# A change to a kernel

A Trainium2 kernel in raw Bass. Each change is traced through the code before it is run; then its result is given, and at the end why.

## The inputs

From the reference program:

~~~python
D_MODEL = 2048
BATCH = 1
SEQ = 256
DEPTH = 1
CHUNK = 64
LEFT_CHUNKS = 8
BAND = LEFT_CHUNKS + 1
MIX_WIDTH = D_MODEL
ATTN_WIDTH = MIX_WIDTH // 2
POOL_WIDTH = MIX_WIDTH - ATTN_WIDTH
HEAD_DIM = 128
N_HEADS = ATTN_WIDTH // HEAD_DIM
REL_CLIP = 128
POOL_WINDOWS = (2, 4, 8, 16)
N_POOL_GROUPS = len(POOL_WINDOWS)
POOL_GROUP = POOL_WIDTH // N_POOL_GROUPS
IN_WIDTH = 3 * ATTN_WIDTH + POOL_WIDTH
D_FF = 5632
CONV_WIDTH = 3
NORM_EPS = 1e-6
DEPTH_2 = 2
Q_BLOCK = 128
N_A = DEPTH_2 // 2
N_B = DEPTH_2 - N_A
RWKV_HEAD = 64
RWKV_HEADS = D_MODEL // RWKV_HEAD
DECAY_LORA = max(32, int(round(1.8 * D_MODEL ** 0.5 / 32)) * 32)
AAA_LORA = max(32, int(round(1.8 * D_MODEL ** 0.5 / 32)) * 32)
GN_EPS = 64e-5
DIFF_HEADS = D_MODEL // 256
DIFF_HEAD_DIM = D_MODEL // DIFF_HEADS // 2
SUBLN_EPS = 1e-5
DEEPNORM_ALPHA = (2.0 * DEPTH_2) ** 0.25
DEEPNORM_BETA = (8.0 * DEPTH_2) ** -0.25
LN_EPS = 1e-5
_drawn_inputs = setup_inputs
def setup_inputs(seed=0):
    out = dict(first_inputs(seed))
    for name, value in second_inputs(seed + 1).items():
        if name != "x":
            out[name + "_2"] = value
    return out
def setup_inputs(seed=0):
    import zlib
    import numpy as np
    out = dict(_drawn_inputs(seed))
    spreads = {}
    factors = {'pre_mix_g': 2.82,
     'rel_bias': 3.571,
     'pool_scale': 2.963,
     'post_mix_g': 2.988,
     'pre_ffn_g': 3.003,
     'conv_b': 5.853,
     'post_ffn_g': 4.209,
     'a_w1_2': 60.31,
     'a_w2_2': 58.872,
     'a_k_k_2': 200.0,
     'a_k_a_2': 4.022,
     'a_gn_g_2': 50.032,
     'a_gn_b_2': 200.0,
     'b_subln_g_2': 8.0,
     'ln_b_2': 3.824}
    for name, (base, spread) in spreads.items():
        noise = np.random.default_rng([zlib.crc32(name.encode()), seed]).standard_normal(out[name].shape)
        drawn = base * np.exp(spread * noise) if base else spread * noise
        out[name] = __import__('jax').numpy.asarray(drawn.astype(out[name].dtype))
    for name, factor in factors.items():
        out[name] = (out[name] * factor).astype(out[name].dtype)
    return out
~~~

## The kernel

This version passes the check below. Parts that the changes do not touch are left out, as marked.

~~~python
import math
from contextlib import ExitStack
import numpy as np
import concourse.bass as bass
from concourse import mybir
F32 = mybir.dt.float32
F32R = mybir.dt.float32r
ALU = mybir.AluOpType
ACT = mybir.ActivationFunctionType
AX = mybir.AxisListType
ds = bass.ds
P = 128
T = 256
D = 2048
KD = D // P
# ... lines 16 to 20 left out
NCH = T // CHUNK
# ... lines 22 to 66 left out
    seen = [(t // CHUNK) <= (x // CHUNK) for x in q]
# ... lines 68 to 77 left out
KU = 4
UNIT_COLS = 256
RAW = 8
# ... lines 81 to 84 left out
    def __call__(self, sem, k=1, what=""):
# ... lines 86 to 91 left out
    def total(self, sem, what=""):
# ... lines 93 to 114 left out
def program(nc, h):
    root = ExitStack()
    sems = {}
    def sem(name):
        sems[name] = root.enter_context(nc.semaphore(name))
        return sems[name]
    def sb(scope, name, shape, dt=F32):
        return scope.enter_context(nc.sbuf_tensor(name, shape, dt))
    def dram(name, shape):
        return nc.dram_tensor(name, shape, F32, kind="Internal").ap()
    with root:
# ... lines 126 to 139 left out
        with ExitStack() as same_place:
            WLO = sb(same_place, "w_lo", [P, RAW, KU, UNIT_COLS], F32R)
        RAWW = sb(root, "raw_w", [P, RAW, KU, UNIT_COLS])
        WHI = sb(root, "w_hi", [P, SPL, KU, UNIT_COLS], F32R)
        X = sb(root, "x", [P, KD, T])
# ... lines 145 to 185 left out
        V = X
        with ExitStack() as s1:
# ... lines 188 to 191 left out
            with ExitStack() as s2:
# ... lines 193 to 199 left out
                with ExitStack() as s3:
                    HTP = sb(s3, "xs_pair", [P, 2, T])
                    DEC = sb(s3, "decay", [P, 2, NCH, CHUNK + 1])
                    with ExitStack() as s4:
                        TB = sb(s4, "inverse_blocks", [P, 2, 4, CHUNK])
                        S = sb(s4, "wkv_s", [P, 4, CHUNK])
                        BONR = sb(s4, "bonus_rows", [P, T])
# ... lines 207 to 214 left out
            with ExitStack() as s2:
# ... lines 216 to 218 left out
                BON = sb(s2, "bonus", [P, KD, T])
# ... lines 220 to 250 left out
            sb(s1, "place_of_o", [P, KD, T])
            L5 = (sb(s1, "ln_sq_5", [P, 2, 4, T]), sb(s1, "ln_mean_5", [P, T]), sb(s1, "ln_var_5", [P, T]), sb(s1, "ln_rstd_5", [P, T]))
        BANKS = root.enter_context(nc.psum_tensor("acc", [P, 4, 2 * T], F32))
        ACC = [BANKS[:, i, :] for i in range(4)]
        AUX = [root.enter_context(nc.psum_tensor(f"aux{i}", [P, 512], F32)) for i in range(4)]
        loaded, const_in = sem("params_loaded"), sem("consts_loaded")
        x_in = [sem(f"x_loaded{q}") for q in range(4)]
        side = sem("side_loaded")
        pool_w_in, pool_mix_ready = sem("pool_w_loaded"), sem("pool_mix_ready")
        landed = [sem(f"raw_landed{i}") for i in range(RAW)]
        hi_made = sem("hi_made")
        lo_made = sem("lo_made")
        unit_done = sem("unit_done")
        acc_free = sem("acc_free")
        low_half = sem("low_half_copied")
        z_ready, conv_done = sem("z_scaled"), sem("conv_done")
        g_ready = sem("silu_g_ready")
        sq_ready, sq_free, y_scaled = sem("sq_ready"), sem("sq_free"), sem("y_by_gain")
        y_sum = sem("column_sums")
        y_part, part_out = sem("partial_sums"), sem("partial_sums_copied")
        var_ready, rstd_ready = sem("var_ready"), sem("rstd_ready")
        normed = sem("normed")
        nh_made = sem("operand_hi_made")
        operand = sem("operand_ready")
        dstep, gstep = sem("dve_step"), sem("pool_step")
        rc_turned, rc_ready, bias_ready = sem("rstd_turned"), sem("rstd_columns_ready"), sem("bias_ready")
        scored, sc_read = sem("scored"), sem("scores_read")
        maxed, expd, probs = sem("maxed"), sem("exp_done"), sem("probs_ready")
        turned, pt_ready = sem("probs_turned"), sem("probs_t_ready")
        pv_done, pv_hi = sem("pv_done"), sem("pv_hi")
        mixed, mixed_hi = sem("pool_mixed"), sem("pool_mixed_hi")
        mix_ready = sem("mix_ready")
        pooled = sem("pooled")
        gelu_done = sem("gelu_done")
        gated, gated_hi, gated_ready = sem("gated"), sem("gated_hi"), sem("gated_ready")
        x_ready = sem("x_ready")
        stored = sem("stored")
        lora_in, xw_ready = sem("lora_loaded"), sem("xw_quarters")
# ... lines 289 to 295 stand in the diff
        kk_norm, kk_ready, kk_wide = sem("kk_norm"), sem("kk_ready"), sem("kk_wide")
        l_ready, ones_ready, decays = sem("log_decay"), sem("decay_ones"), sem("decays_ready")
        rk_ready, bonus_sum = sem("rk_product"), sem("bonus_sum")
        tile_done = sem("tile_prepared")
        lt_done, lt_ready = sem("lt_done"), sem("lt_ready")
        lt_stored = [sem("lt_stored_even"), sem("lt_stored_odd")]
        inv_in, inv_init = sem("lt_loaded"), sem("inverse_started")
        inverted, t_stored = sem("inverted"), sem("inverse_stored")
        prep_done, tok_done = sem("pairs_done"), sem("tok_turned")
        pairs_read, rest_out, tok_out = sem("pairs_read"), sem("output_pairs_read"), sem("tok_ready")
        t_loaded = [sem("t_loaded_even"), sem("t_loaded_odd")]
        t_zero, cross_zero, s_read = sem("t_zeroed"), sem("cross_zeroed"), sem("wkv_s_read")
        v_done, vc_ready, w_done, ws_ready = sem("v_tok_turned"), sem("v_tok_ready"), sem("wkv_w_done"), sem("wkv_xw_ready")
        x_done, xs_ready, u_done, us_ready = sem("wkv_x_done"), sem("wkv_x_ready"), sem("wkv_u_done"), sem("wkv_u_ready")
        s_done, s_ready = sem("wkv_s_done"), sem("wkv_s_ready")
        y_done, y_out = sem("wkv_y_done"), sem("wkv_y_out")
        gn_sq, gn_sq_sum, gn_read = sem("gn_squares"), sem("gn_sq_sum"), sem("gn_sums_read")
        gn_var, gn_rstd = sem("gn_var"), sem("gn_rstd")
        gn_stored, gn_loaded, gn_wide = sem("gn_rows_stored"), sem("gn_wide_loaded"), sem("gn_rstd_wide")
        gn_out, gn_gated, gn_hi, gn_ready = sem("gn_out"), sem("gn_gated"), sem("gn_hi"), sem("gn_ready")
        xm_ready = sem("ln_over_spread")
        xc_ready, xn_ready = sem("ln_centred"), sem("ln_scaled")
        dist_in, lam_prod, lam_sum, lam_exp = sem("dist_loaded"), sem("lam_products"), sem("lam_sum"), sem("lam_exp")
        d_scored, d_read, d_max, d_exp, d_probs = sem("diff_scored"), sem("diff_scores_read"), sem("diff_maxed"), sem("diff_exp"), sem("diff_probs")
        d_turned, d_pt, d_pv, o_out = sem("diff_turned"), sem("diff_probs_t"), sem("diff_pv"), sem("diff_o")
        o_sum, o_var, o_rstd, o_wide = sem("o_sum"), sem("o_var"), sem("o_rstd"), sem("o_rstd_wide")
        o_scaled, o_gated, o_hi, o_ready = sem("o_scaled"), sem("o_gated"), sem("o_hi"), sem("o_ready")
        FIRST_TILES = 2 * KD - 4 + KD + 2 * KF + 3 * KD
        ALL_TILES = FIRST_TILES + 4 * KD
        block = root.enter_context(nc.Block())
        w_in = h["w_in"][0]
        w_up, w_down = h["w_up"][0], h["w_down"][0]
        GROUPS = [(0, 16), (16, 16), (32, 12)]
        W1S = RAWW[:, 0:3, :, :].rearrange("p a b c -> p (a b c)").rearrange("p (w k n) -> p w k n", w=2, k=KD)
        W2S = RAWW[0:LORA + 1, 4:8, :, :].rearrange("p a b c -> p (a b c)").rearrange("p (w n) -> p w n", w=2)
        H = CHUNK // 2
        UNITS = 8 * (8 + 4 + 4)
        for _, tiles in GROUPS:
            UNITS += 8 * (tiles // 2 + 4)
        OPERANDS = 4 + 8 + 8 + 4
        WOVEN = [(0, B3, R), (2, A3, V), (3, B3, G4)]
        NW = 32 * len(WOVEN)
        def slot_of(n):
            return (n if n < 8 else n + 4 if n < 16 else n + 8) % RAW
        def prep_at(f):
            return 20 + 9 * f // 4
        def pair_at(s_, p):
            return (4, 36)[s_ - 1] + 7 * p // 2
        PREP = {prep_at(f): f for f in range(KD)}
        PAIRS = {pair_at(s_, p): (s_, p) for s_ in (1, 2) for p in range(8)}
        INVERSE_FROM, INVERSE_OVER = 69, 20
        def inverse_steps(n):
            done = [min(max(0, x - INVERSE_FROM), INVERSE_OVER) * (H - 1) // INVERSE_OVER for x in (n, n + 1)]
            return range(*done)
        SCORES_AT = [12, 13, 20, 21, 28, 29, 33, 33]
        MAX_AT = [15, 16, 23, 24, 31, 32, 35, 35]
        NORM_AT = [16, 17, 24, 25, 32, 33, 36, 36]
        TURNS_AT = [16, 17, 24, 25, 32, 33, 35, 35]
        PAIR_AT = [7, 11, 15, 19, 23, 27, 31, 34]
        MIX_AT = [1, 2, 4, 5, 7, 8, 10, 11]
        DEPTH_W_O = (2, 3, 0, 1)
        def heads_at(n, table, later=0):
            return [h_ for h_, at_ in enumerate(table) if at_ + later == n]
        def diff_steps(n, first, per=4, over=8):
            return [h_ for h_ in range(over) if first + per * h_ == n]
        WIDE_AT = [38, 41, 44, 47, 55, 57, 59, 61]
        GATE_AT = [42, 46, 50, 54, 59, 61, 65, 68]
        BEFORE_Q = ALL_TILES + 2 * KD + 8
# ... lines 364 to 370 stand in the diff
        STEPS = [(g, c) for g in range(4) for c in range(NCH)]
        def part(x, h, f, c):
            return x[64 * h:64 * h + 64, f, c * CHUNK:(c + 1) * CHUNK]
        @block.sync
        def _(sp):
            seen = Counts(sp)
            def weights(iters, at, ku=KU, kt0=0, by_depth=0):
                if by_depth:
                    for n in range(8):
                        w, col = at(0, n % 2)
                        sp.wait_ge(unit_done, seen(unit_done))
                        sp.dma_start(RAWW[:, n, :, :], w.rearrange("(k p) n -> p k n", p=P)[:, n // 2 * ku:(n // 2 + 1) * ku, ds(col, UNIT_COLS)])\
                          .then_inc(landed[n], 16)
                    iters -= 1
                if not iters:
                    return
                with seen.loop(iters, {unit_done: RAW}) as i:
                    for b in range(2):
                        w, col = at(i, b)
                        col = col + by_depth
                        wk = w.rearrange("(k p) n -> p k n", p=P)
                        for q in range(4):
                            u = 4 * b + q
                            sp.wait_ge(unit_done, seen(unit_done))
                            sp.dma_start(RAWW[:, u, 0:ku, :],
                                         wk[:, kt0 + q * ku:kt0 + (q + 1) * ku, ds(col, UNIT_COLS)])\
                              .then_inc(landed[u], 16)
            sp.dma_start(PV[:, :], h["params"]).then_inc(loaded, 16)
            for q in range(4):
                sp.dma_start(X[:, 4 * q:4 * q + 4, :], h["x_t"][4 * q * P:4 * (q + 1) * P].rearrange("(k p) t -> p k t", p=P))\
                  .then_inc(x_in[q], 16)
            sp.dma_start(CF[:, 0:NFIX], h["consts"][:, 0:NFIX]).then_inc(const_in, 16)
            sp.dma_start(CF[:, NFIX:], h["consts"][:, CCOL["tri"]:CCOL["expand"]]).then_inc(const_in, 16)
            weights(2, lambda i, b: (w_in, i * 512 + (3 * HALF + b * 256)), by_depth=512)
            sp.wait_ge(operand, 4)
            band0 = CCOL["band"]
            for dst, src in ((INVC[:, :, :], h["consts"][:, CCOL["invcount"]:CCOL["invcount"] + 4 * T].rearrange("p (g t) -> p g t", g=4)),
# ... lines 408 to 414 left out
            def unit_rows(n, w, q, col):
                sp.wait_ge(unit_done, seen(unit_done))
                sp.dma_start(RAWW[:, n % 8, :, :], w.rearrange("(k p) n -> p k n", p=P)[:, q * KU:(q + 1) * KU, col:col + UNIT_COLS])\
                  .then_inc(landed[n % 8], 16)
# ... lines 419 to 429 left out
            def load_t(n):
                g, c = STEPS[n]
# ... lines 432 to 437 left out
                          .then_inc(t_loaded[m], 16)
            def store_lt(f):
                sp.wait_ge(lt_ready, f + 1)
                dst = lt_dram[8 * f:8 * f + 8].rearrange("(c h) b s t -> h b s c t", h=2)
                for hh in range(2):
                    for b in range(2):
                        at = 64 * hh + H * b
                        sp.dma_start(dst[hh, b], (XS, US)[f % 2][at:at + H, :, H * b:H * b + H]).then_inc(lt_stored[f % 2], 16)
            def woven_weights(n):
                s_, i, b, q = WOVEN[n // 32][0], n % 32 // 8, n // 4 % 2, n % 4
                if 12 <= n < 16:
                    sp.wait_ge(low_done, 2)
                elif 20 <= n < 24:
                    sp.wait_ge(lora_done, KD)
                else:
                    sp.wait_ge(unit_done, RAW + UNITS + (n - 4 if 8 <= n < 24 else n - 8) + 1)
                wk = h["a_w_in_2"][0, s_].rearrange("(k p) n -> p k n", p=P)
                sp.dma_start(RAWW[:, slot_of(n), :, :], wk[:, q * KU:(q + 1) * KU, i * 512 + b * 256:i * 512 + b * 256 + UNIT_COLS])\
                  .then_inc(landed[slot_of(n)], 16)
            def lora_weights_1():
                sp.wait_ge(unit_done, RAW + UNITS + 4)
                for w, n in enumerate(("a_w1_2", "a_a1_2")):
                    sp.dma_start(W1S[:, w, :, :], h[n][0].rearrange("(k p) n -> p k n", p=P)).then_inc(lora_in, 16)
            def lora_weights_2():
                sp.wait_ge(unit_done, RAW + UNITS + 12)
                for w, n in enumerate(("a_w2_2", "a_a2_2")):
                    sp.dma_start(W2S[0:LORA, w, :], h[n][0]).then_inc(lora_in, 16)
                sp.dma_start(W2S[LORA:LORA + 1, :, :], h["lora_bias"]).then_inc(lora_in, 16)
            for n in range(NW):
                if n == 8:
                    lora_weights_1()
                if n == 16:
                    lora_weights_2()
                woven_weights(n)
                if n - 17 in PREP:
                    store_lt(PREP[n - 17])
                if n == 71:
# ... lines 475 to 480 stand in the diff
            sp.wait_ge(t_zero, 1)
# ... lines 482 to 493 stand in the diff
                sp.wait_ge(gn_stored, 16 * (g + 1))
                rows = g_dram[g].rearrange("(i r) t -> r i t", r=32)
                if g:
# ... lines 497 to 506 stand in the diff
            sp.wait_ge(bon_done, KD)
            sp.dma_start(X[:, :, :], x_dram).then_inc(x_back, 16)
            weights(3, lambda i, b: (h["a_w_out_2"][0], i * 512 + 512 + b * 256))
            sp.wait_ge(gn_ready, KD)
            sp.dma_start(DIST[:, :, :], h["consts"][:, CCOL["dist"]:CCOL["dist"] + 2 * T].rearrange("p (q t) -> p q t", q=2))\
                .then_inc(dist_in, 16)
            weights(4, lambda i, b: (h["w_k_shared_2"], i * 512 + b * 256), by_depth=512)
            for i in range(4):
                weights(1, lambda i_, b: (h["w_v_shared_2"], i * 512 + b * 256), by_depth=512)
            weights(8, lambda i, b: (h["b_w_qg_2"][0], i * 512 + b * 256))
            weights(4, lambda i, b: (h["b_w_out_2"][0], i * 512 + b * 256), by_depth=512)
            out = h["out"].rearrange("(k p) t -> p k t", p=P)
            for q in range(4):
                sp.wait_ge(xn_ready, 8 + 2 * (q + 1))
                sp.dma_start(out[:, 4 * q:4 * q + 4, :], X[:, 4 * q:4 * q + 4, :]).then_inc(stored, 16)
            sp.wait_ge(stored, 64)
        @block.gpsimd
        def _(pool):
            seen = Counts(pool)
            pool.sem_inc(unit_done, RAW)
            pool.sem_inc(acc_free, 4)
            pool.sem_inc(sq_free, 2)
            pool.memset(LOW[LORA:LORA + 1, :, :], 1.0).then_inc(low_one, 1)
            pool.wait_ge(low_one, 1)
            def link(ins):
                ins.then_inc(gstep, 1)
                pool.wait_ge(gstep, seen(gstep))
            pool.wait_ge(z_ready, 4)
            src, dst, first = U, PA, 0
            for n, w in enumerate(POOL_WINDOWS):
                r = w // 2
                link(pool.tensor_tensor(dst[:, first:, r:], src[:, first:, r:], src[:, first:, 0:T - r], ALU.add))
                link(pool.tensor_copy(dst[:, first:, 0:r], src[:, first:, 0:r]))
                src, dst, first = dst, (PB if dst is PA else PA), first + 2
            pool.wait_ge(side, 3 * 16)
            for g in range(4):
                W = (PA, PB)[g % 2][:, 2 * g:2 * g + 2, :]
                link(pool.tensor_tensor(W, W, INVC[:, g:g + 1, :].broadcast_to([P, 2, T]), ALU.mult))
                pool.tensor_tensor(W, W, U[:, 2 * g:2 * g + 2, :], ALU.subtract).then_inc(pooled, 1)
            for n in range(8):
                for q in range(2):
                    b = pool.tensor_tensor(BIAS[:, n, q, :], TOEP[:, n, (1 - q) * P:(1 - q) * P + T], BAND[:, q, :], ALU.add)
                b.then_inc(bias_ready, 1)
            pool.wait_ge(operand, OPERANDS)
            pool.memset(DEC[:, :, :, 0:1], 1.0).then_inc(ones_ready, 1)
            pool.wait_ge(unit_done, RAW + UNITS + 64)
            link(pool.memset(TT[:, :, :, :], 0.0))
            pool.memset(TT[:, :, :, :].rearrange("p b s t -> p b (s t)")[:, :, 0:H * H:H + 1], 1.0).then_inc(inv_init, 1)
            pool.wait_ge(tile_done, KD)
            pool.memset(TB[:, :, :, :], 0.0).then_inc(t_zero, 1)
            pool.wait_ge(unit_done, RAW + UNITS + NW)
# ... lines 558 to 563 stand in the diff
                y2 = BET[:, 2 * p_:2 * p_ + 2, :]
                pool.tensor_tensor(y2, y2, G4[:, 2 * p_:2 * p_ + 2, :], ALU.mult).then_inc(gn_gated, 1)
        @block.tensor
        def _(pe):
            seen = Counts(pe)
            def unit(op, b, q, slot, ku=KU):
                if q == 0:
                    pe.wait_ge(acc_free, seen(acc_free, 2))
                for k in range(ku):
                    kt = q * ku + k
                    first, last = kt == 0, kt == 4 * ku - 1
                    for f in range(2):
                        pe.matmul(ACC[2 * b + f], WHI[:, q, k, f * P:(f + 1) * P], op[:, kt, :, :].rearrange("p h t -> p (h t)"),
                                  start=first, stop=False)
                    for f in range(2):
                        mm = pe.matmul(ACC[2 * b + f][:, 0:T], WLO[:, slot, k, f * P:(f + 1) * P], op[:, kt, 0, :], start=False, stop=last)
                mm.then_inc(unit_done, 1)
            def pairs_of(sem_):
                base = seen(sem_, 8) - 8
                return [(sem_, base + p_ + 1) for p_ in range(8)]
            def first_body(op, gates, after={}, depth=(0, 1, 2, 3)):
                for x, q in enumerate(depth):
                    halves_of = [(0, 0), (0, 1), (1, 0), (1, 1)] if x < 3 else [(0, 0), (1, 0), (0, 1), (1, 1)]
                    for pr, b in halves_of:
                        if b == 0:
                            pe.wait_ge(*gates[2 * x + pr])
                        if pr == 0:
                            pe.wait_ge(lo_made, seen(lo_made))
                        if x + pr == 0:
                            pe.wait_ge(acc_free, seen(acc_free, 2))
                        for k in (2 * pr, 2 * pr + 1):
                            kt, first, last = 4 * q + k, x + k == 0, x + k == 6
                            for f in range(2):
                                pe.matmul(ACC[2 * b + f], WHI[:, (2 * x + b) % 4, k, f * P:(f + 1) * P],
                                          op[:, kt, :, :].rearrange("p h t -> p (h t)"), start=first, stop=False)
                            for f in range(2):
                                mm = pe.matmul(ACC[2 * b + f][:, 0:T], WLO[:, 2 * x + b, k, f * P:(f + 1) * P], op[:, kt, 0, :],
                                               start=False, stop=last)
# ... lines 602 to 605 left out
            def gemm(iters, op, gates, ku=KU, side=None, first=None):
# ... lines 607 to 693 left out
            def pv(n):
# ... lines 695 to 698 left out
                elif n < 7:
# ... lines 700 to 768 left out
            def expand(bank, rows, f):
                for h_ in range(2):
                    mm = pe.matmul(bank[64 * h_:64 * h_ + 64, :], IDENT[0:32, 2 * f + h_:2 * f + h_ + 1].broadcast_to([32, CHUNK]), rows,
                                   start=True, stop=True)
                return mm
            def expand_of_four(bank, rows, f):
                at = 32 * (f % 4)
                for h_ in range(2):
                    r = at + 2 * (f // 4) + h_
                    mm = pe.matmul(bank[64 * h_:64 * h_ + 64, :], IDENT[at:at + 32, r:r + 1].broadcast_to([32, CHUNK]),
                                   rows[at:at + 32, :], start=True, stop=True)
                return mm
            def kk_expand(f):
# ... lines 782 to 786 left out
                expand_of_four(AUX[f % 2 * 2][:, 0:T], INVR, f).then_inc(kk_wide, 1)
# ... lines 788 to 798 left out
                if n % 32 < 4:
                    pe.wait_ge(*gates[n // 32][n % 4])
                pe.wait_ge(lo_made, seen(lo_made))
                unit(WOVEN[n // 32][1], n // 4 % 2, n % 4, slot_of(n))
                if n == 7:
                    lora_first()
                if n in (9, 11, 13, 15):
                    four_head_sums(AUX[2], (n - 9) // 2, kk_sq, kk_summed)
                if n == 15:
                    lora_second()
                if n in PREP:
                    kk_expand(PREP[n])
                if n - 7 in PREP and PREP[n - 7] % 4 == 3:
                    four_head_sums(AUX[3], PREP[n - 7] // 4, rk_ready, bonus_sum)
                if n - 8 in PREP:
                    lt_product(PREP[n - 8])
            pe.wait_ge(acc_free, seen.total(acc_free) + 4)
            pe.wait_ge(rows_out, 1)
            def halves(bank, n, lhs, rhs, start, stop):
                for i in range(4):
                    for h_ in range(2):
                        mm = pe.matmul(bank[64 * h_:64 * h_ + 64, i * n:(i + 1) * n], lhs(h_, i), rhs(h_, i),
                                       start=(start and i == 0), stop=(stop and i == 3))
                return mm
            def stacked(x):
                return lambda h_, i: x[64 * h_:64 * h_ + 64, i, :]
            def at(x, n):
                g, c = STEPS[n]
                return lambda h_, i: part(x, h_, 4 * g + i, c)
            def pairs(n):
                g, c = STEPS[n]
                rho_kappa = lambda h_, i: RK[64 * h_:64 * h_ + 64, :, 4 * g + i, c * CHUNK:(c + 1) * CHUNK]
                if n:
                    pe.wait_ge(rest_out, n)
                halves(ACC[0], P, at(K, n), rho_kappa, True, True)
                halves(ACC[1], P, at(BET, n), rho_kappa, True, True).then_inc(prep_done, 1)
            def turns(n):
                one = lambda h_, i: IDENT[64 * h_:64 * h_ + 64, 64 * h_:64 * h_ + 64]
# ... lines 837 to 853 stand in the diff
                    mm = pe.matmul(bank[32 * i:32 * i + 32, :], HEADSEL[:, 30:62], GSQ[:, i, :], start=True, stop=True)
                mm.then_inc(gn_sq_sum, 1)
            def last_rows_wide():
                pe.wait_ge(gn_rstd, 4)
                for i in range(4):
                    for h_ in range(2):
                        r = 32 * i + h_
                        mm = pe.matmul(AUX[i][64 * h_:64 * h_ + 64, 0:T],
                                       IDENT[32 * i:32 * i + 32, r:r + 1].broadcast_to([32, CHUNK]), GROWS[32 * i:32 * i + 32, 1, :],
                                       start=True, stop=True)
                    if i % 2:
                        mm.then_inc(gn_wide, 1)
            def step(n):
                g, c = STEPS[n]
                m = n % 2
                sm = lambda k: stacked(small(m, k))
                inverse = stacked(TB[:, m, :, :])
                y = ACC[3][:, 0:T]
                pe.wait_ge(pairs_read, n + 1)
                pe.wait_ge(vc_ready, n + 1)
                mm = halves(AUX[0], CHUNK, sm(AKK), sm(VTOK4), True, c == 0)
                if c > 0:
                    pe.wait_ge(s_ready, 3 * g + c)
                    mm = halves(AUX[0], CHUNK, at(KAP, n), stacked(S), False, True)
                mm.then_inc(x_done, 1)
                if n + 1 < len(STEPS):
                    pairs(n + 1)
                if n:
                    pe.wait_ge(gn_sq, n)
                if c > 0:
                    halves(y, CHUNK, stacked(S), at(R, n), True, False).then_inc(s_read, 1)
                pe.wait_ge(t_loaded[m], 64 * (n // 2 + 1))
                pe.wait_ge(xs_ready, n + 1)
                if c == 1 and g:
                    pe.wait_ge(gn_read, g)
                halves(AUX[1], CHUNK, inverse, stacked(XS), True, True).then_inc(u_done, 1)
                pe.wait_ge(tok_out, n + 1)
                if c < 3:
                    halves(AUX[3], CHUNK, sm(KT), sm(VTOK4), True, False)
                pe.wait_ge(us_ready, 2 * n + 1)
                halves(AUX[0], CHUNK, sm(CROSS), stacked(US), True, True).then_inc(w_done, 1)
                if n + 1 < len(STEPS):
                    turns(n + 1)
                pe.wait_ge(ws_ready, n + 1)
                halves(AUX[1], CHUNK, inverse, stacked(XS), True, True).then_inc(u_done, 1)
                pe.wait_ge(us_ready, 2 * n + 2)
                if c < 3:
                    halves(AUX[3], CHUNK, sm(BT), stacked(US), False, True).then_inc(s_done, 1)
                if c == 0 and g:
                    head_squares(AUX[1][:, T:], g - 1)
# ... lines 904 to 910 stand in the diff
                step(n)
            pe.wait_ge(gn_sq, 4 * NCH)
            gemm(4, C4, [], side=sum_of(X, AUX[1]),
                 first=lambda: first_body(C4, [(gn_ready, 4 * (n // 2 + 1)) for n in range(6)] + [(gn_ready, 14), (gn_ready, 16)],
                                          after={0: lambda: head_squares(AUX[1][:, 0:T], 3), 2: last_rows_wide}))
            gather(AUX[1], L4[1])
            SQB[0] = L4[0]
            square_sum()
            first_body(A5, pairs_of(operand))
            gemm(3, A5, [])
            token_rows(A5, 4)
            def scores(n, m):
                if m == 0:
                    pe.wait_ge(acc_free, 4 + BEFORE_Q + 2 * n + 2)
                if n + m:
                    pe.wait_ge(d_read, 2 * n + m)
                for q in range(2):
                    mm = pe.matmul(AUX[0][:, q * T:(q + 1) * T], Q5[:, 2 * n + m, q * P:(q + 1) * P],
                                   KS5[:, 2 * n + m, :], start=(q == 0), stop=(q == 1))
                mm.then_inc(d_scored, 1)
            def turn(n):
                pe.wait_ge(d_probs, n + 1)
                if n >= 1:
                    pe.wait_ge(d_pt, n)
                for j, (q, kt) in enumerate(((0, 0), (1, 0), (1, 1))):
                    mm = pe.transpose(AUX[2][:, j * P:(j + 1) * P], SS5[:, n % 2, q, kt * P:(kt + 1) * P], IDENT)
                mm.then_inc(d_turned, 1)
            def pv(n):
                pe.wait_ge(d_pt, n + 1)
                if n >= 1:
                    pe.wait_ge(o_out, n)
                else:
                    pe.wait_ge(acc_free, 4 + BEFORE_Q)
                for d in range(2):
                    pe.matmul(AUX[3][:, d * T:(d + 1) * T], VT5[:, 0, 2 * n + d, :], PT5[:, n % 2, 0:T], start=(d == 0), stop=False)
                    mm = pe.matmul(AUX[3][:, d * T + P:(d + 1) * T], VT5[:, 1, 2 * n + d, :], PT5[:, n % 2, T:384], start=False, stop=(d == 1))
                mm.then_inc(d_pv, 1)
# ... lines 948 to 955 left out
            def o_widen(n):
# ... lines 957 to 960 left out
                pe.matmul(AUX[1][:, T:], IDENT[at:at + 32, at:at + 1].broadcast_to([32, P]), RS5[at:at + 32, r, :], start=True, stop=True)\
# ... lines 962 to 988 left out
        def _(act):
# ... lines 990 to 993 left out
            def split_unit(u, ku=KU):
                act.wait_ge(landed[u], seen(landed[u], 16))
                act.wait_ge(unit_done, seen(unit_done))
                act.activation(WHI[:, u % 4, 0:ku, :], RAWW[:, u, 0:ku, :], ACT.Copy).then_inc(hi_made, 1)
            def split(b, ku=KU, between=None, at=3):
# ... lines 999 to 1002 left out
            def gemm(iters, evac, pending=None, ku=KU, keep=False, ahead=False, by_depth=False, written_out=False):
# ... lines 1004 to 1011 left out
                if by_depth:
# ... lines 1013 to 1023 left out
                    with seen.loop(iters - 2, {**{s: 16 for s in landed}, unit_done: 8, (unit_done, "tile"): 8,
# ... lines 1025 to 1043 left out
                with seen.loop(iters - 1, {**{s: 16 for s in landed}, unit_done: 8, (unit_done, "tile"): 8,
# ... lines 1045 to 1129 left out
            for n in range(32 + 8):
                if n == 3:
                    v_out(1)
                elif n in PAIR_AT:
# ... lines 1134 to 1306 left out
            for n in range(NW):
                slot = slot_of(n)
                act.wait_ge(landed[slot], seen(landed[slot], 16))
                act.wait_ge(unit_done, seen(unit_done))
                act.activation(WHI[:, n % 4, :, :], RAWW[:, slot, :, :], ACT.Copy).then_inc(hi_made, 1)
                if n == 3:
                    pend()
                elif n % 4 == 3:
# ... lines 1315 to 1336 left out
                if n == 64:
                    act.wait_ge(bonus_sum, KD)
                    act.activation(BONR[:, :], AUX[3][:, 0:T], ACT.Copy).then_inc(rows_out, 1)
# ... lines 1340 to 1343 left out
            def v_copy(n):
                act.wait_ge(v_done, n + 1)
                act.activation(small(n % 2, VTOK4), w4(AUX[2][:, 0:T]), ACT.Copy).then_inc(vc_ready, 1)
# ... lines 1347 to 1354 left out
            def step(n):
                g, c = STEPS[n]
# ... lines 1357 to 1366 left out
                if n + 1 < len(STEPS):
# ... lines 1368 to 1370 left out
                if n == len(STEPS) - 1:
# ... lines 1372 to 1378 left out
            for n in range(len(STEPS)):
# ... lines 1380 to 1455 left out
            for n in range(64 + 8):
                if n == 3:
                    v_out(3)
                elif n % 4 == 3 and n < 68:
# ... lines 1460 to 1483 left out
        def _(dve):
# ... lines 1485 to 1491 left out
            def split_unit(u, ku=KU):
                dve.wait_ge(hi_made, seen(hi_made))
                dve.tensor_tensor(WLO[:, u, 0:ku, :], RAWW[:, u, 0:ku, :],
                                  WHI[:, u % 4, 0:ku, :].bitcast(F32), ALU.subtract)\
                   .then_inc(lo_made, 1)
            def split(b, ku=KU, between=None, at=3):
# ... lines 1498 to 1501 left out
            def gemm(iters, evac, pending=None, ku=KU, keep=False, ahead=False, by_depth=False):
# ... lines 1503 to 1562 left out
            def add_pair(p_):
                y2, x2 = Y[:, 2 * p_:2 * p_ + 2, :], X[:, 2 * p_:2 * p_ + 2, :]
                dve.wait_ge(y_scaled, seen(y_scaled))
                link(dve.tensor_tensor(y2, y2, N2[3][:, :].unsqueeze(1).broadcast_to([P, 2, T]), ALU.mult))
# ... lines 1567 to 1591 left out
            def spread():
                def evac(i, j0):
# ... lines 1594 to 1599 left out
                    dve.tensor_tensor(z, z, RSTD1[:, :].unsqueeze(1).broadcast_to([P, 2, T]), ALU.mult).then_inc(z_ready, 1)
# ... lines 1601 to 1610 left out
            def pair_out(p_):
# ... lines 1612 to 1615 left out
                if p_ % 2:
                    dve.wait_ge(acc_free, seen(acc_free, 0, "tile"))
                    dve.tensor_tensor(z, z, RSTD1[:, :].unsqueeze(1).broadcast_to([P, 2, T]), ALU.mult).then_inc(z_ready, 1)
# ... lines 1619 to 1679 left out
            def up_evac(t0):
                cw, cb = COL["conv_w"], COL["conv_b"]
                def conv(i, j0):
# ... lines 1683 to 1688 left out
                    link(dve.tensor_tensor(FOLD[:, j0:j0 + 2, :], FOLD[:, j0:j0 + 2, :], N2[3][:, :].unsqueeze(1).broadcast_to([P, 2, T]), ALU.mult))
# ... lines 1690 to 1851 left out
            def inverse_step(s_):
# ... lines 1853 to 1857 left out
                link(dve.tensor_tensor(o, LT[:, :, s_:s_ + 1, s_ + 1:].broadcast_to([P, 2, n, r]),
                                       TT[:, :, 0:n, s_:s_ + 1].broadcast_to([P, 2, n, r]), ALU.mult))
# ... lines 1860 to 1865 left out
            for n in range(NW):
                dve.wait_ge(hi_made, seen(hi_made))
                dve.tensor_tensor(WLO[:, slot_of(n), :, :], RAWW[:, slot_of(n), :, :], WHI[:, n % 4, :, :].bitcast(F32), ALU.subtract)\
# ... lines 1869 to 1871 left out
                elif n % 4 == 3:
# ... lines 1873 to 1894 left out
            def read_pairs(n):
                m = n % 2
                dve.wait_ge(prep_done, n + 1)
                if n >= 2:
                    dve.wait_ge(y_done, n - 1)
                k2, b2 = split_pairs(ACC[0]), split_pairs(ACC[1])
                dve.tensor_tensor(small(m, AKK), k2[:, :, 1, :], TRI_S.unsqueeze(1).broadcast_to([P, 4, CHUNK]), ALU.mult)
                dve.tensor_tensor(small(m, CROSS)[:, :, H:], b2[:, :, 1, H:], QUARTER[:, 0:H].unsqueeze(1).broadcast_to([P, 4, H]), ALU.mult)\
                    .then_inc(pairs_read, 1)
            def read_rest(n):
                m = n % 2
                tri_i = TRI_I.unsqueeze(1).broadcast_to([P, 4, CHUNK])
                for k, bank in ((ARK, ACC[0]), (ARB, ACC[1])):
                    ins = dve.tensor_tensor(small(m, k), split_pairs(bank)[:, :, 0, :], tri_i, ALU.mult)
                ins.then_inc(rest_out, 1)
            def operand_lo(g, half=None):
                dve.wait_ge(gn_hi, g + 1 if half is None else 4 + half)
                a, b = (4 * g, 4 * g + 4) if half is None else (4 * g + 2 * half, 4 * g + 2 * half + 2)
                dve.tensor_tensor(C4L[:, a:b, :], BET[:, a:b, :], C4H[:, a:b, :].bitcast(F32), ALU.subtract).then_inc(gn_ready, b - a)
            def step(n):
                g, c = STEPS[n]
                more = n + 1 < len(STEPS)
                if more:
                    read_pairs(n + 1)
                dve.wait_ge(w_done, n + 1)
                dve.tensor_tensor(XS[:, :, :], AUX[0][:, 0:T].rearrange("p (i c) -> p i c", i=4), XS[:, :, :], ALU.add).then_inc(ws_ready, 1)
                if more:
                    read_rest(n + 1)
                if c < 3:
                    dve.wait_ge(s_done, 3 * g + c + 1)
                    ps = AUX[3][:, 0:T].rearrange("p (i c) -> p i c", i=4)
                    if c > 0:
                        dve.wait_ge(s_read, 3 * g + c)
                        link(dve.tensor_tensor(S[:, :, :], ps, S[:, :, :], ALU.add))
                        ps = S[:, :, :]
                    elif g > 0:
                        dve.wait_ge(s_read, 3 * g)
                    dve.tensor_tensor(S[:, :, :], ps, GCE[:, 4 * g:4 * g + 4, c:c + 1].broadcast_to([P, 4, CHUNK]), ALU.mult)\
# ... lines 1933 to 1940 stand in the diff
                    dve.wait_ge(gn_loaded, 32 * g)
                    head_pair(2 * (g - 1) + c - 2, [GWIDE[:, 2 * (c - 2) + k, :] for k in range(2)])
            def head_variance(sums, g):
                dve.wait_ge(gn_sq_sum, g + 1)
                dve.tensor_scalar(GROWS[:, 0, :], sums, 1.0 / CHUNK, GN_EPS, ALU.mult, ALU.add).then_inc(gn_read, 1)
                dve.wait_ge(gn_read, g + 1)
                dve.reciprocal(GROWS[:, 0, :], GROWS[:, 0, :]).then_inc(gn_var, 1)
            def head_pair(p_, rstd2):
                dve.wait_ge(bon_done, 2 * p_ + 2)
                for k in range(2):
                    f = 2 * p_ + k
                    gg = COL["a_gn_g_2"] + f
                    ins = dve.scalar_tensor_tensor(BET[:, f, :], BET[:, f, :], PV[:, gg:gg + 1], rstd2[k], ALU.mult, ALU.mult)
                link(ins)
                for k in range(2):
                    f = 2 * p_ + k
                    gb = COL["a_gn_b_2"] + f
                    ins = dve.scalar_tensor_tensor(BET[:, f, :], BET[:, f, :], PV[:, gb:gb + 1], BON[:, f, :], ALU.add, ALU.add)
                ins.then_inc(gn_out, 1)
            dve.wait_ge(t_stored, 16)
            dve.wait_ge(cross_zero, 1)
            read_pairs(0)
            read_rest(0)
            for n in range(len(STEPS)):
                step(n)
                if 8 <= n < 12:
                    split_unit(n - 8)
            operand_lo(1)
            head_variance(AUX[1][:, 0:T], 3)
            operand_lo(2)
            split_unit(4)
            for half in range(2):
                dve.wait_ge(gn_wide, half + 1)
                head_pair(6 + half, [AUX[2 * half + k][:, 0:T] for k in range(2)])
                split_unit(5 + half)
            operand_lo(3, 0)
            split_unit(7)
# ... lines 1978 to 1989 left out
            def layer_norm(which, bufs, tiles, lo=None):
# ... lines 1991 to 1998 left out
                wide = lambda v, n: v[:, :].unsqueeze(1).broadcast_to([P, n, T])
# ... lines 2000 to 2061 left out
            def head_scaled(n):
                dve.wait_ge(o_wide, n + 1)
                dve.tensor_tensor(Q5[:, 2 * n:2 * n + 2, :], Q5[:, 2 * n:2 * n + 2, :],
                                  AUX[1][:, T:].unsqueeze(1).broadcast_to([P, 2, T]), ALU.mult).then_inc(o_scaled, 1)
# ... lines 2066 to 2099 left out
def kernel(**inputs):
# ... lines 2101 to 2103 left out
    arrays = {n: x[n] for n in ("w_in", "pool_w", "w_o", "w_up", "w_down", "a_w_in_2", "a_w1_2", "a_w2_2", "a_a1_2",
                                "a_a2_2", "a_w_out_2", "w_k_shared_2", "w_v_shared_2", "b_w_qg_2", "b_w_out_2")}
# ... lines 2106 to 2110 left out
    rows = x["rel_bias"][0][:, np.clip(distance, -P, P) + P]
    arrays["bias_rows"] = np.ascontiguousarray(rows.transpose(1, 0, 2))
# ... lines 2113 to 2118 left out
~~~

## The check

Each version is built for the chip and then run in the instruction-level simulator with its race detector on. The run must end, and the outputs must be finite and agree with the reference within bounds. A version can fail by a data race, a semaphore race, a deadlock, NaN or inf, wrong values, a read of memory that it has not written, or a refusal by the build. The simulator fills memory that was never written with NaN and refuses most reads of bytes that still belong to an earlier tile.

## Change 1, to the kernel above

~~~diff
--- before.py
+++ after.py
@@ -289,7 +289,7 @@
         x_spilled, x_back, x_scaled = sem("x_spilled"), sem("x_reloaded"), sem("x_scaled")
         scan_in, low_one, kf_ready = sem("scan_loaded"), sem("lora_one_row"), sem("k_factor")
         k_scaled, up_decays = sem("k_by_factor"), sem("up_decays")
-        rows_out, bon_wide, bon_done = sem("bonus_rows_out"), sem("bonus_wide"), sem("bonus_done")
+        rows_out, bon_stored, bon_in, bon_done = sem("bonus_rows_out"), sem("bonus_stored"), sem("bonus_wide_loaded"), sem("bonus_done")
         low_done, low_ready = sem("lora_low_done"), sem("lora_low_ready")
         lora_done, sig_ready = sem("lora_done"), sem("sigmoids_ready")
         kk_summed, kk_sq, kk_inverse = sem("kk_summed"), sem("kk_squares"), sem("kk_inverse")
@@ -364,7 +364,7 @@
         def by_chunk(x):
             return x.rearrange("p (c t) -> p c t", c=NCH)
         lt_dram, t_dram, x_dram = dram("lt_scratch", (P, 2, H, H)), dram("t_scratch", (P, 2, H, H)), dram("x_scratch", (P, KD, T))
-        g_dram = dram("head_rstd_scratch", (3, P, T))
+        g_dram, b_dram = dram("head_rstd_scratch", (3, P, T)), dram("bonus_scratch", (P, T))
         def small(m, n):
             return SMALL[:, m, n, :].rearrange("p (i c) -> p i c", i=4)
         CROSS, AKK, BT, KT, VTOK4, ARK, ARB = range(7)
@@ -475,6 +475,9 @@
                     for even_odd in lt_stored:
                         sp.wait_ge(even_odd, 64 * KD // 2)
                     sp.dma_start(LT[:, :, :, :], lt_dram).then_inc(inv_in, 16)
+                if n == 84:
+                    sp.wait_ge(rows_out, 1)
+                    sp.dma_start(b_dram, BONR[:, :]).then_inc(bon_stored, 16)
             seen(unit_done, NW)
             sp.wait_ge(inverted, 1)
             sp.dma_start(t_dram, TT[:, :, :, :]).then_inc(t_stored, 16)
@@ -482,12 +485,18 @@
             sp.wait_ge(t_stored, 16)
             load_t(0)
             load_t(1)
-            def first_eight(w):
-                for n in range(8):
-                    sp.wait_ge(unit_done, seen(unit_done))
-                    sp.dma_start(RAWW[:, n, :, :], w.rearrange("(k p) n -> p k n", p=P)[:, n // 2 * KU:(n // 2 + 1) * KU,
-                                                                                       n % 2 * UNIT_COLS:(n % 2 + 1) * UNIT_COLS])\
-                      .then_inc(landed[n], 16)
+            def first_unit(n, w):
+                sp.wait_ge(unit_done, seen(unit_done))
+                sp.dma_start(RAWW[:, n, :, :], w.rearrange("(k p) n -> p k n", p=P)[:, n // 2 * KU:(n // 2 + 1) * KU,
+                                                                                   n % 2 * UNIT_COLS:(n % 2 + 1) * UNIT_COLS])\
+                  .then_inc(landed[n], 16)
+            def spread_bonus(g):
+                if g:
+                    sp.wait_ge(bon_done, 4 * g)
+                rows = b_dram.rearrange("(i r) t -> r i t", r=32)
+                for h_ in range(2):
+                    sp.dma_start(BON[64 * h_:64 * h_ + 64, 4 * g:4 * g + 4, :], rows[2 * g + h_:2 * g + h_ + 1].broadcast_to([64, 4, T]))\
+                      .then_inc(bon_in, 16)
             def spread_rows(g):
                 sp.wait_ge(gn_rstd, g + 1)
                 sp.dma_start(g_dram[g], GROWS[:, 1, :]).then_inc(gn_stored, 16)
@@ -497,10 +506,14 @@
                     sp.wait_ge(gn_out, 2 * g)
                 for h_ in range(2):
                     sp.dma_start(GWIDE[64 * h_:64 * h_ + 64, :, :], rows[h_:h_ + 1].broadcast_to([64, 4, T])).then_inc(gn_loaded, 16)
-            first_eight(h["a_w_out_2"][0])
+            sp.wait_ge(bon_stored, 16)
             for n in range(2, 4 * NCH):
                 sp.wait_ge(y_done, n - 1)
                 load_t(n)
+                if n < 6:
+                    spread_bonus(n - 2)
+                elif n < 14:
+                    first_unit(n - 6, h["a_w_out_2"][0])
                 if n >= 7 and n % 4 == 3:
                     spread_rows(n // 4 - 1)
             sp.wait_ge(v_done, 4 * NCH)
@@ -558,6 +571,10 @@
             for m in range(2):
                 z = pool.memset(small(m, CROSS), 0.0)
             z.then_inc(cross_zero, 1)
+            for g in range(4):
+                pool.wait_ge(bon_in, 32 * (g + 1))
+                b4 = BON[:, 4 * g:4 * g + 4, :]
+                pool.tensor_tensor(b4, b4, V[:, 4 * g:4 * g + 4, :], ALU.mult).then_inc(bon_done, 4)
             pool.wait_ge(g_ready, 8)
             for p_ in range(8):
                 pool.wait_ge(gn_out, p_ + 1)
@@ -837,17 +854,11 @@
                 centre = lambda h_, i: CENTRE[64 * h_:64 * h_ + 64, 64 * h_:64 * h_ + 64]
                 if n:
                     pe.wait_ge(tok_out, n)
-                if n > 1:
-                    pe.wait_ge(bon_done, n - 1)
-                elif n:
+                if n:
                     pe.wait_ge(vc_ready, n)
                 halves(AUX[2], CHUNK, at(V, n), centre, True, True).then_inc(v_done, 1)
                 halves(ACC[2][:, 0:T], CHUNK, at(BET, n), one, True, False)
                 halves(ACC[2][:, T:], CHUNK, at(K, n), one, False, True).then_inc(tok_done, 1)
-            def bonus_wide(n):
-                if n + 1 < len(STEPS):
-                    pe.wait_ge(vc_ready, n + 2)
-                expand_of_four(AUX[2][:, T:], BONR, n).then_inc(bon_wide, 1)
             def head_squares(bank, g):
                 pe.wait_ge(gn_sq, 4 * g + 4)
                 for i in range(4):
@@ -904,7 +915,6 @@
                 pe.wait_ge(rest_out, n + 1)
                 halves(y, CHUNK, sm(VTOK4), sm(ARK), c == 0, False)
                 halves(y, CHUNK, stacked(US), sm(ARB), False, True).then_inc(y_done, 1)
-                bonus_wide(n)
             pairs(0)
             turns(0)
             for n in range(len(STEPS)):
@@ -1933,8 +1943,6 @@
                        .then_inc(s_ready, 1)
                 if not more:
                     operand_lo(0)
-                dve.wait_ge(bon_wide, n + 1)
-                dve.tensor_tensor(BON[:, n, :], AUX[2][:, T:], V[:, n, :], ALU.mult).then_inc(bon_done, 1)
                 if c == 0 and g:
                     head_variance(AUX[1][:, T:], g - 1)
                 if c >= 2 and g:
~~~

### Trace

1. The hunks in the diff's order.
 - Semaphores: `bon_wide` goes; `bon_stored` and `bon_in` come.
 - DRAM scratch `b_dram`, (P, T).
 - SP, woven loop at n == 84: `BONR` is stored to `b_dram`.
 - SP: `first_eight` becomes `first_unit(n, w)`; `spread_bonus(g)` is new and broadcasts `b_dram` rows into `BON`.
 - SP, recurrence loop: bonus groups at n = 2..5, weight units at n = 6..13.
 - Pool: four multiplies `BON *= V`, `bon_done` +4 each.
 - PE: `turns` waits on `tok_out` and `vc_ready`, no longer on `bon_done`; `bonus_wide` and its call go (AUX[2][:, T:] no longer written there).
 - DVE: the wait on `bon_wide` and the product into `BON` go.

2. Semaphore budget. The net change is one more. Counting the printed `sem(...)` calls gives about 156 names, below the 256 on the core, of which some are reserved. Likely nothing is refused here.

3. `BONR` store. ACT writes it at n == 64: `act.wait_ge(bonus_sum, KD)`, then a copy of all 128 partitions with `rows_out` +1. PE makes the last head sums at n − 7 = `prep_at(15)` = 20 + 33 = 53, so n = 60. SP waits `rows_out` ≥ 1 after issuing woven unit 84, whose own wait already asks for 77 woven units done. PE unit 76 needs the ACT split of n = 76, which follows n = 64 on ACT. No cycle, and the store reads written bytes.

4. Which row goes to which tile? Old: `at = 32 * (f % 4)`, `r = at + 2 * (f // 4) + h_`. New: `"(i r) t -> r i t", r=32` puts DRAM row 32i + r at [r, i]; `rows[2 * g + h_:...]` gives rows 32i + 2g + h for i = 0..3, written to tile 4g + i. With f = 4g + i the two agree. f = 6, h = 1: old 64 + 2 + 1 = 67; new i = 2, g = 1, 64 + 3 = 67. f = 15, h = 0: 96 + 6 = 102 both ways. Destination and source are both [64, 4, T], fp32, partitions in dim 0. The values match.

5. DRAM read after write. `sp.wait_ge(bon_stored, 16)` stands before the loop. One DMA feeds that semaphore, so 16 means that all has landed, as the DMA page asks for dependent DMAs.

6. Can two groups' DMAs meet one wait on `bon_in`? Group 0 gives 32 in two DMAs. Pool waits 32, multiplies, gives `bon_done` 4. `spread_bonus(1)` starts with `sp.wait_ge(bon_done, 4 * g)` = 4, so its DMAs are issued only after 32 was reached. The same holds for 64, 96 and 128. The full total is waited on each time, so early engine counts of a later DMA cannot fill the wait.

7. SP against Pool. At n = 3 SP stands on `bon_done` 4, which needs Pool past `cross_zero` and `bon_in` 32, already issued at n = 2. Pool's waits ahead of it are `tile_done`, `unit_done` and others met before the recurrence. DVE needs `cross_zero` before `read_pairs(0)`, and Pool gives it before the new loop. At n = 5 SP waits `bon_done` 12, from group 2 issued at n = 4. `load_t(n)` precedes each bonus group, and the next `load_t` is only delayed. No cycle.

8. `bon_done` readers. Increments are 4, 8, 12, 16. `head_pair(p_)` waits 2p + 2: p = 0 needs 2 and meets 4; p = 1 needs 4; p = 7 needs 16. First use is DVE step 6; all four groups are issued by SP n = 5, gated by `y_done` 4, that is PE step 3. The X reload waits `bon_done` KD = 16, after Pool's last read of V (= X), and `v_done` 4·NCH covers PE's reads. Closed.

9. Is V whole when Pool reads it? V comes from woven units 32..63. Pool's `unit_done, RAW + UNITS + NW` asks for unit 95, and PE's `acc_free` waits in units 64 on pace the evacuations. Besides, `bon_in` follows `y_done` 1, and PE passed `pe.wait_ge(acc_free, seen.total(acc_free) + 4)` before its first step. The V evacuation itself is left out, but this order covers it. Pool's operands are SBUF only, with 1024 elements per partition; GpSimd touches no PSUM. Each multiply uses its own tiles, so Pool neighbours need no link.

10. What lived in the bytes of `BON` before? It was written tile by tile, tile n after step n; now group 0 follows `y_done` 1 and group 3 follows `y_done` 4. The placement lines are left out. Printed scopes show it over the preparation buffers; `y_done` 1 lies behind `xs_ready`, `ws_ready` and `us_ready`, and SP itself waited `t_stored`. A buffer that dies between steps 4 and 15 and lies under a late tile is not shown.

11. AUX[2] after the removal. `turns(n)` waits `vc_ready` n, so ACT has finished reading AUX[2][:, 0:T] of n − 1 before PE rewrites it. The half [T:] has no writer or DVE reader in the recurrence now, so fewer engines meet on that bank. At the end `last_rows_wide` writes AUX[2] after step 15's `vc_ready` 16. Closed.

12. Did PE rely on `bon_done` for anything else? It told PE that DVE had reached the end of step n − 2. ACC[0]/ACC[1] have `rest_out`; ACC[2] has `tok_out`; AUX[0] has `ws_ready`; AUX[3] has `s_ready` at c > 0, and at c == 0 the last read was covered by `s_ready` at c == 3; ACC[3] has `gn_sq`; AUX[1][:, T:] has `gn_read`. Each keeps its wait.

13. Did DVE rely on `bon_wide`? In steps 0..14 the following work has its own waits: `y_done` n − 1 for `small`, `s_read` for S, `gn_sq_sum` for head sums. S written at the end of one step is read in the next behind `s_done`, itself behind `s_ready`. After step 15, `operand_lo(1)` formerly followed `bon_wide` 16, so PE was done. It still waits `gn_hi` 2. Where ACT issues that is left out; `C4L`'s placement is too, so no failure follows from printed lines. `head_variance(…, 3)` has `gn_sq_sum` 4.

14. Weight units moved. `first_unit` 0..7 come at n = 6..13; unit 3 needs `y_done` 8 and DVE splits it after step 11. `first_unit(7)` needs `y_done` 12, and its split comes after the loop. ACT's matching positions are left out, but DVE's split waits on `hi_made` from them. Eight calls of `seen(unit_done)` and one `landed` increment per slot remain, so the later `weights` counts are unchanged.

15. Weighing. Rows, counts, waits and bank sharing all close on printed lines. The riskiest new access is the DMA into `BON` ahead of Pool's in-place product, closed by `pool.wait_ge(bon_in, 32 * (g + 1))` with SP's `bon_done` gate. What is left is hidden placement (steps 10 and 13), as a possible race only. The forecast is a pass.

Verdict before the run: it passes the check (chance of passing: 82 in 100).

### Result

The version passed the check. It also gave the right result on a Trainium2 chip.

## Why change 1 passed

A near version failed with a semaphore race:

~~~text
SemaphoreRace: SP (I-1157) increments semaphore 172:bonus_wide_loaded from 32 to 48 and is not ordered after Pool (I-1728)'s wait for it >= 32, which can be met by SP (I-1150) (incremented it to 16), SP (I-1151) (incremented it to 32) and also by SP (I-1151) (incremented it to 32) and this update: on hardware the wait may pass after either.
~~~

From that version to this one:

~~~diff
--- before.py
+++ after.py
@@ -492,4 +492,6 @@
                   .then_inc(landed[n], 16)
             def spread_bonus(g):
+                if g:
+                    sp.wait_ge(bon_done, 4 * g)
                 rows = b_dram.rearrange("(i r) t -> r i t", r=32)
                 for h_ in range(2):
~~~

The riskiest point is `bon_in`, one semaphore shared by eight DMAs: two for each of the four bonus groups. Pool waits for `32 * (g + 1)` and then multiplies that group in place.

The line that keeps this right is `sp.wait_ge(bon_done, 4 * g)` under `if g:`. SP issues group g only after Pool has passed its wait for 32·g and finished that product. Every increment that can meet a wait is therefore already due to it: 32, 64, 96 and 128 are each the full total issued so far.

The near version lacks exactly that wait. Its message shows I-1150 and I-1151 taking the semaphore to 16 and 32, while I-1157 takes it from 32 to 48 without being ordered after Pool's wait for 32. I-1157 is likely the first DMA of group 1.

The deciding rule is in the message and in the Trainium skill on DMA engines: a DMA's 16 increments come from engines that finish independently, so a later DMA's early increments can fill an earlier DMA's count. On a chip, Pool could then multiply `BON` rows that have not landed (near version on a chip: not run). The wait adds no cycle: the gate before group g waits for Pool's product of group g − 1, and of the bonus DMAs that product needs only ones that SP has already issued.

The trace in hindsight. Step 6 decided it: it named the `bon_done` gate that the near version lacks, and showed that each total is waited on before the next group's DMAs start. Step 7 showed that the gate closes no cycle.



Steps 9, 10, 13 and 14 leaned in part on left-out lines: the evacuation of V, the bytes under `BON`, the place of `C4L`, and ACT's splits. The race detector's clean run settles these for the simulator. The right result on the chip shows no harm in that run, but does not by itself prove each ordering.

To carry over. When several DMAs in turn raise one semaphore and a consumer waits on rising totals, check that each DMA beyond a total is ordered after the consumer's wait for that total or after the increments that the wait counted, and that a gate which gives this order needs nothing issued after it.
